# A change to a kernel

A Trainium2 kernel in Tile for eight cores. Each change is traced through the code before it is run; then its result is given, and at the end why.

## The inputs

From the reference program:

~~~python
D_MODEL = 1024
BATCH = 1
SEQ = 512
DEPTH = 2
DEC_BATCH = 1
DEC_SEQ = 512
PAST_LEN = 128
N_META = 16
N_MIXERS = 2
N_GDN_LAYERS = (DEPTH + 1) // 2
N_MLA_LAYERS = DEPTH // 2
NORM_EPS = 1e-6
GDN_HEADS = 8
GDN_DK = 128
GDN_DV = 256
GDN_CONV = 5
GDN_CHUNK = 64
GDN_QK_WIDTH = GDN_HEADS * GDN_DK
GDN_V_WIDTH = GDN_HEADS * GDN_DV
GDN_CONV_CH = 2 * GDN_QK_WIDTH + GDN_V_WIDTH
GDN_IN = GDN_CONV_CH + GDN_V_WIDTH + 4 * GDN_HEADS
MLA_HEADS = 16
MLA_Q_LORA = 512
MLA_KV_LORA = 256
MLA_NOPE = 128
MLA_ROPE = 64
MLA_DQK = MLA_NOPE + MLA_ROPE
MLA_DV = 128
MLA_V_WIDTH = MLA_HEADS * MLA_DV
MLA_IN = MLA_Q_LORA + MLA_KV_LORA + MLA_ROPE + MLA_V_WIDTH
ROPE_THETA = 10000.0
Q_BLOCK = 128
kernel_name = 'hybrid_gdn_mla_bidir_encoder'
_drawn_inputs = setup_float32
def setup_float32(seed: int = 0) -> dict:
    key = jax.random.key(0)
    ks = jax.random.split(key, 20)
    f32 = jnp.float32
    def nrm(k, shape, scale):
        return jax.random.normal(k, shape, f32) * scale
    def gain(k, shape):
        return 1.0 + 0.02 * jax.random.normal(k, shape, f32)
    dt = jnp.exp(jax.random.uniform(ks[6], (N_GDN_LAYERS, 2, GDN_HEADS), f32,
                                    math.log(0.001), math.log(0.1)))
    dt_bias = dt + jnp.log(-jnp.expm1(-dt))
    a_log = jnp.log(jax.random.uniform(ks[5], (N_GDN_LAYERS, 2, GDN_HEADS), f32, 1.0, 16.0))
    return {
        'x_prompt': nrm(ks[0], (BATCH, SEQ, D_MODEL), 1.0),
        'x_sample': nrm(ks[1], (DEC_BATCH, DEC_SEQ, D_MODEL), 1.0),
        'meta_tokens': nrm(ks[2], (N_META, D_MODEL), 1.0),
        'ln_g': gain(ks[3], (DEPTH, D_MODEL)),
        'gdn_w_in': nrm(ks[4], (N_GDN_LAYERS, D_MODEL, GDN_IN), D_MODEL ** -0.5),
        'gdn_conv_w': nrm(ks[7], (N_GDN_LAYERS, GDN_CONV, GDN_CONV_CH), GDN_CONV ** -0.5),
        'gdn_a_log': a_log,
        'gdn_dt_bias': dt_bias,
        'gdn_o_norm_g': gain(ks[8], (N_GDN_LAYERS, GDN_DV)),
        'gdn_w_out': nrm(ks[9], (N_GDN_LAYERS, GDN_V_WIDTH, D_MODEL), GDN_V_WIDTH ** -0.5),
        'mla_w_in': nrm(ks[10], (N_MLA_LAYERS, D_MODEL, MLA_IN), D_MODEL ** -0.5),
        'mla_q_norm_g': gain(ks[11], (N_MLA_LAYERS, MLA_Q_LORA)),
        'mla_kv_norm_g': gain(ks[12], (N_MLA_LAYERS, MLA_KV_LORA)),
        'mla_w_uq': nrm(ks[13], (N_MLA_LAYERS, MLA_Q_LORA, MLA_HEADS * MLA_DQK), MLA_Q_LORA ** -0.5),
        'mla_w_ukv': nrm(ks[14], (N_MLA_LAYERS, MLA_KV_LORA, MLA_HEADS * (MLA_NOPE + MLA_DV)), MLA_KV_LORA ** -0.5),
        'mla_qk_q_g': gain(ks[15], (N_MLA_LAYERS, MLA_DQK)),
        'mla_qk_k_g': gain(ks[16], (N_MLA_LAYERS, MLA_DQK)),
        'mla_w_out': nrm(ks[17], (N_MLA_LAYERS, MLA_V_WIDTH, D_MODEL), MLA_V_WIDTH ** -0.5),
    }
def setup_float32(seed=0):
    import zlib
    import numpy as np
    out = dict(_drawn_inputs(seed))
    spreads = {}
    factors = {'ln_g': 3.461,
     'gdn_o_norm_g': 5.683,
     'mla_q_norm_g': 8.0,
     'mla_kv_norm_g': 8.0,
     'mla_qk_q_g': 8.0,
     'mla_qk_k_g': 8.0}
    for name, (base, spread) in spreads.items():
        noise = np.random.default_rng([zlib.crc32(name.encode()), seed]).standard_normal(out[name].shape)
        drawn = base * np.exp(spread * noise) if base else spread * noise
        out[name] = __import__('jax').numpy.asarray(drawn.astype(out[name].dtype))
    for name, factor in factors.items():
        out[name] = (out[name] * factor).astype(out[name].dtype)
    return out
def setup_inputs():
    return {k: jnp.asarray(v).astype(jnp.bfloat16) for k, v in setup_float32(0).items()}
~~~

## The kernel

This version passes the check below. Parts that the changes do not touch are left out, as marked.

~~~python
import math
import numpy as np
import concourse.bass as bass
from concourse import mybir
from concourse.kernels.custom_comms import mesh
F16 = mybir.dt.float16
BF16 = mybir.dt.bfloat16
F32 = mybir.dt.float32
ACT = mybir.ActivationFunctionType
OP = mybir.AluOpType
AX = mybir.AxisListType
GROUPS = [list(range(8))]
ALL8 = ("core_a", "core_b", "hbm")
EPS = 1e-6
SLOTS = {
    "win": 0,
    "wo": 0,
    "hT0": 12288,
    "hT1": 20480,
    "wuq_b": 28672,
    "cvw": 31744,
    "gg": 31744,
    "dg": 32768,
    "wz": 32768,
    "fr0": 32768,
    "g0": 37888,
    "pre0": 37888,
    "on0": 37888,
    "mt": 39936,
    "so0": 40448,
    "fr1": 40960,
    "junk": 41984,
    "pre1": 42144,
    "xg": 44032,
    "hn0": 46080,
    "qkv0": 46400,
    "mg": 48128,
    "y2": 49152,
    "mn": 50176,
    "vtok0": 50624,
    "h20": 51200,
    "hsend0": 52224,
    "h21": 52224,
    "At0": 53184,
    "hsend1": 53248,
    "fs": 53248,
    "cvc": 54272,
    "st0": 54368,
    "stm": 54400,
    "Af00": 55744,
    "Af01": 58304,
    "Af02": 60864,
    "zs0": 63424,
    "gsc": 63424,
    "wba": 64576,
    "gsel": 65088,
    "gtmp0": 65248,
    "gtmp1": 65344,
    "gtmp2": 65440,
    "wmi": 65536,
    "gtmp3": 65536,
    "qkn0": 65536,
    "gtmp4": 65632,
    "onehot": 65728,
    "alog": 65760,
    "dtb": 65792,
    "na": 65824,
    "wkv_b": 67648,
    "hmT": 69696,
    "Uc0": 71744,
    "ktok0": 73664,
    "kbg00": 74944,
    "kbg01": 76224,
    "kk0": 77504,
    "qkv1": 78848,
    "PT": 78848,
    "lnq": 83072,
    "vrow": 87296,
    "S16_00": 87296,
    "so1": 87296,
    "cr0": 89088,
    "S16_01": 89856,
    "vn00": 92416,
    "kd00": 94976,
    "pmeta": 96256,
    "At1": 96480,
    "cr1": 96480,
    "Af10": 99040,
    "qkn1": 101600,
    "Dc0": 101600,
    "dec00": 102880,
    "xT": 103872,
    "dec01": 103904,
    "eg00": 104928,
    "eg01": 105952,
    "T640": 106976,
    "vtok1": 108096,
    "lnr": 108096,
    "ktok1": 110656,
    "X640": 110656,
    "Dt0": 111680,
    "c16": 112320,
    "Af11": 116512,
    "ze": 116512,
    "Af12": 119072,
    "prob": 120608,
    "zs1": 121632,
    "wuq": 123776,
    "X320": 126848,
    "S16_10": 126848,
    "qn0": 126848,
    "S16_11": 129408,
    "qn1": 129920,
    "vn01": 131968,
    "on1": 131968,
    "sqq": 132992,
    "vn10": 134528,
    "v160": 136064,
    "vn11": 137088,
    "v161": 138624,
    "kbg10": 139648,
    "ec": 140928,
    "rope": 141184,
    "sq": 143296,
    "h11": 143296,
    "rrq": 145408,
    "krz0": 145408,
    "ysend0": 147520,
    "kd01": 149632,
    "ysend1": 149632,
    "krz1": 149632,
    "yr0": 151744,
    "atn00": 153856,
    "yr1": 153856,
    "atn01": 155136,
    "h10": 155968,
    "Tf00": 156416,
    "Tf01": 157696,
    "hg": 158080,
    "qg00": 158976,
    "Uc1": 160192,
    "kn0": 160192,
    "kbg11": 162112,
    "kn1": 162304,
    "kd10": 163392,
    "sqk": 164416,
    "kd11": 164672,
    "kk1": 165952,
    "kg": 166528,
    "atn10": 167232,
    "atn11": 168512,
    "rr": 168640,
    "Tf10": 169792,
    "ckv": 170752,
    "Tf11": 171072,
    "X321": 172352,
    "x": 172864,
    "mo": 174912,
    "wkv": 176960,
    "wT00": 179008,
    "zr0": 179008,
    "wT01": 180288,
    "zr1": 181056,
    "wT10": 181568,
    "wT11": 182848,
    "z20": 183104,
    "Dc1": 184128,
    "z21": 185152,
    "qg01": 185408,
    "qg10": 186464,
    "osend0": 187200,
    "qg11": 187520,
    "dec10": 188576,
    "osend1": 189248,
    "dec11": 189600,
    "Dt1": 190624,
    "orc0": 191296,
    "orc1": 193344,
    "hn10": 195392,
    "eg10": 196448,
    "hn11": 196448,
    "sqh": 197504,
    "rs2": 198560,
    "eg11": 199616,
    "kpe": 199616,
    "T641": 200640,
    "sqp": 200672,
    "X641": 201664,
    "kr": 201728,
    "junk2": 202688,
    "kr2": 202784,
    "beta": 203200,
    "gl": 203296,
    "g16": 203392,
    "decm": 203456,
# ... lines 196 to 206 left out
    "vc": 209984,
    "c32": 210080,
    "rq0": 210144,
    "rq1": 210208,
}
def input_shard_spec():
    return {
        "x_prompt": (None, ALL8, None),
        "x_sample": (None, ALL8, None),
        "gdn_a_log": (None, None, ALL8),
        "gdn_dt_bias": (None, None, ALL8),
        "mla_w_uq": (None, None, ALL8),
        "mla_w_ukv": (None, None, ALL8),
    }
class Lazy:
    def __init__(self, make):
        self.make, self.made = make, {}
    def __getitem__(self, i):
        if i not in self.made:
            self.made[i] = self.make(i)
        return self.made[i]
def _const16():
# ... lines 229 to 240 left out
        ring = (t[:, None] // m == t[None, :] // m) & (t[:, None] // w != t[None, :] // w)
# ... lines 242 to 244 left out
    c["identc"] = np.tile(np.eye(32), (4, 1))
# ... lines 246 to 266 left out
def _rope_tables():
    pos = np.concatenate([16 + np.arange(512).reshape(8, 64), np.arange(16).reshape(8, 2)], 1).reshape(-1).astype(np.float32)
    inv = (10000.0 ** (-np.arange(0, 64, 2, dtype=np.float32) / 64)).astype(np.float32)
    ang = pos[None, :] * inv[:, None]
    cos = np.tile(np.cos(ang), (4, 1))
    sin = np.tile(np.sin(ang), (4, 1))
    return np.concatenate([cos, sin], 1).astype(np.float16)
def _const32():
    c = np.zeros((128, 16), np.float32)
    c[:, 0] = EPS
    c[:, 1] = math.log(128.0 ** -0.5)
    c[:, 2] = math.log(192.0 ** -0.5)
    c[:, 3] = 1.0
    c[:, 4:12] = 1.0
    c[:16, 12] = 1.0
    return c
def kernel(tc, ins, outs):
    from contextlib import ExitStack
    with ExitStack() as st:
        _build(tc, ins, outs, st)
def _build(tc, ins, outs, st):
    nc = tc.nc
    V, S, P, T = nc.vector, nc.scalar, nc.gpsimd, nc.tensor
# ... lines 290 to 292 left out
    def sb(name, shape, dt=F16, bufs=None, tag=None):
        return pool.tile(shape, dt, name=name, tag=tag or name, bufs=bufs or 1, offset=SLOTS[tag or name])
    def ps1(name, shape, dt=F32, b=0):
        if b == "w":
            return pp.tile(shape, dt, name=name, tag="w", bufs=2, offset=12288)
        return pp.tile(shape, dt, name=name, tag=f"g{b}", bufs=4, offset=8192 * b)
    nosync = mybir.DependencyInfo(mybir.DependencyClass.NoSync, mybir.DependencyReason.DATA)
    epoch = {"load": None, "users": []}
    def table(name):
        load = S.preload_act_table_set(name)
        for u in epoch["users"]:
            tc.add_manual_dep(load.ins, u.ins.name, nosync, reason="table order")
        epoch["load"], epoch["users"] = load, []
    marks = {}
    def act(out, in_, f, **kw):
        ins = marks["act"] = S.activation(out=out, in_=in_, func=f, **kw)
        if f in (ACT.Silu, ACT.Exp, ACT.Ln):
            tc.add_manual_dep(ins.ins, epoch["load"].ins.name, nosync, reason="table order")
            epoch["users"].append(ins)
        return ins
    pe = {"last": None, "after": None}
    def behind(ins, prev):
        tc.add_manual_dep(ins.ins, prev.ins.name, nosync, reason="engine order")
        return ins
    def mm(out, l, r, start=True, stop=True):
        pe["last"] = T.matmul(out, l, r, start=start, stop=stop)
        if pe["after"] is not None:
            tc.add_manual_dep(pe["last"].ins, pe["after"].ins.name, nosync, reason="engine order")
        return pe["last"]
    def tt(out, a, b, op=OP.mult, eng=None):
        return (eng or V).tensor_tensor(out, a, b, op)
    def ts(out, a, s, eng=None):
        if eng is P:
            return P.tensor_scalar(out, a, s, 1.0, OP.mult, OP.mult)
        return V.tensor_scalar(out, a, s, None, OP.mult)
    def stt(out, a, s, b, op0=OP.mult, op1=OP.mult):
        return V.scalar_tensor_tensor(out, a, s, b, op0, op1)
    LNEXP, SILU = "natural_log_exp_and_others", "silu_and_others"
# ... lines 331 to 336 left out
    c32d = nc.inline_tensor(_const32(), name="own_c32")
    c32 = sb("c32", [128, 16], F32)
    adma(out=c32[:], in_=c32d[:, :])
    c16n, coff = _const16()
    c16d = nc.inline_tensor(c16n, name="own_c16")
    c16 = sb("c16", [128, c16n.shape[1]], F16)
    dma(out=c16[:, 0:128], in_=c16d[:, 0:128])
    def K(name, r=slice(0, 128), c=None):
        o, w = coff[name]
        if c is None:
            return c16[r, o:o + w]
        return c16[r, o + c.start:o + c.stop]
    mt = sb("mt", [16, 1024], BF16)
    dma(out=mt[:], in_=ins["meta_tokens"][:, :])
    eps = c32[:, 0:1]
    ident = K("ident")
    ident_b = sb("ident_b", [128, 128], BF16)
# ... lines 354 to 374 left out
    def late_loads():
        def dma(**kw):
            return behind(nc.sync.dma_start(**kw), lead)
        nc.sync.dma_start(out=win[:, :, 256:512], in_=wsrc[:, bass.ds(pid * 256 + 2048, 256)].rearrange("(k p) c -> p k c", p=128))
        lead = nc.sync.dma_start(out=win[:, :, 512:768], in_=wsrc[:, bass.ds(pid * 256 + 4096, 256)].rearrange("(k p) c -> p k c", p=128))
# ... lines 380 to 399 left out
    def load_wmi():
        wmi = sb("wmi", [128, 8, 832], BF16)
        for i in range(2):
            dma(out=wmi[:, 4 * i:4 * i + 4, :], in_=wmsrc[:, 4 * i:4 * i + 4, 0:832])
        return wmi
    table("natural_log_exp_and_others")
    junk = sb("junk", [128, 1024], BF16)
    st0 = sb("st0", [128, 4], F32)
    xg = sb("xg", [128, 1024], F16)
    act(junk[:], x[:], ACT.Square, accum_out=st0[:, 0:1])
    tt(xg[:], x[:], g0[:])
    act(st0[:, 1:2], st0[:, 0:1], ACT.Ln, scale=1.0 / 1024, bias=eps)
    act(st0[:, 2:3], st0[:, 1:2], ACT.Exp, scale=-0.5)
    hn0 = sb("hn0", [128, 1024], F16)
    ts(hn0[:], xg[:], st0[:, 2:3])
# ... lines 415 to 428 left out
    tt(mg[:], mt[:], g0[0:16, :])
    act(stm[:, 1:2], stm[:, 0:1], ACT.Ln, scale=1.0 / 1024, bias=eps[0:16])
    act(stm[:, 2:3], stm[:, 1:2], ACT.Exp, scale=-0.5)
    mn = sb("mn", [16, 1024], F16)
    ts(mn[:], mg[:], stm[:, 2:3])
# ... lines 434 to 447 left out
    for i in range(20):
        tap = ts(dg[:, i, :], ident, cvc[:, i // 5, i % 5:i % 5 + 1], eng=P if i % 2 else V)
        if i % 2:
            tc.add_manual_dep(tap.ins, gate.ins.name, nosync, reason="engine order")
# ... lines 452 to 459 left out
    def residual_rows():
        pt = ps1("initc", [128, 8, 128], BF16)
        for k in range(8):
            T.transpose(pt[:, k, :], x[:, 128 * k:128 * k + 128], ident_b[:])
        for b in range(2):
            (S.copy if b else V.tensor_copy)(xT[:, :, b, 0:64], pt[:].rearrange("p k (b t) -> p k b t", b=2)[:, :, b])
        pt = ps1("initd", [128, 8, 2], BF16)
        for k in range(8):
            T.transpose(pt[:, k, :], mo[:, 128 * k:128 * k + 128], ident_b[0:2, 0:2])
        for b in range(2):
            V.tensor_copy(xT[:, :, b, 64:66], pt[:])
    def vectors():
        pt = ps1("inite", [128, 20], BF16)
        T.transpose(pt[:], vrow[:], ident_b[0:20, 0:20])
        V.tensor_copy(vc[:], pt[:])
        for k in range(4):
            wq3 = wuq_b[:, k, :].rearrange("p (h c) -> p h c", h=2)
            ts(wuq[:, k, 0:256].rearrange("p (h c) -> p h c", h=2), wq3[:, :, 0:128], vc[:, 8 + k:9 + k], eng=P)
            ts(wuq[:, k, 256:384].rearrange("p (h c) -> p h c", h=2), wq3[:, :, 128:192], vc[:, 8 + k:9 + k], eng=P)
        for k in range(2):
            ts(wkv[:, k, :], wkv_b[:, k, :], vc[:, 12 + k:13 + k], eng=P)
        ts(rotq[:], K("rot"), vc[:, 17:18], eng=P)
        ts(rotk[:], K("rot"), vc[:, 19:20], eng=P)
# ... lines 483 to 485 left out
    def proj_meta(b, lo, hi):
        pm = ps1("pjma", [128, 6, 16])
        for m in range(lo, hi):
            for k in range(8):
                mm(pm[:, m, :], win[:, k, 128 * m:128 * m + 128], hmT[:, k, 0:16], k == 0, k == 7)
        V.tensor_copy(pmeta[:, lo:hi, :], pm[:, lo:hi, :])
    def proj_qkv(b, ms=(0, 1, 2, 3)):
        if ms[0] == 0:
            P.memset(pre[b][:, :, 0:2], 0.0)
            P.memset(pre[b][:, :, 530:532], 0.0)
        V.tensor_copy(pre[b][:, ms[0]:ms[-1] + 1, 2:18], pmeta[:, ms[0]:ms[-1] + 1, :])
        project(b, ms)
    def proj_z(b):
        table(SILU)
        act(zs[b][:, :, 512:528], pmeta[:, 4:6, :], ACT.Silu)
        project(b, (4, 5))
    def project(b, ms):
        for m in ms:
# ... lines 504 to 512 left out
            else:
                act(zs[b][:, m - 4, 0:512], pm[:], ACT.Silu)
    def zscale(b):
        for m in range(2):
            ts(zs[b][:, m, :], zs[b][:, m, :], vc[:, 14 + m:15 + m])
# ... lines 518 to 525 left out
    def gates():
        for u in (4, 5, 6, 7):
            gate_rows(u)
        finish_gates()
    gps = []
    def gate_rows(u):
        if not gps:
            gps.append(ps1("gata", [128, 9, 32], b=1))
        pb = gps[0]
        for u in (u,):
            for k in range(8):
                if u < 8:
                    for i in range(2):
                        mm(pb[64 * i:64 * i + 64, u, :], hTv[u // 4][:, 2 * (u % 4) + i, k, :], wba[:, k, :],
                           k == 0, k == 7)
                else:
                    mm(pb[:, u, :], hmT[:, k, :], wba[:, k, :], k == 0, k == 7)
    def finish_gates():
# ... lines 544 to 546 left out
        V.tensor_reduce(gsel[:].rearrange("p u a -> p (u a)"), gsc[:].rearrange("p u (a h) -> p (u a) h", h=8),
                        AX.X, OP.add)
        act(gt_[0][:], gsel[:, :, 0:2], ACT.Exp, scale=-1.0)
        V.tensor_scalar(gt_[1][:], gt_[0][:], 1.0, None, OP.add)
        V.reciprocal(beta[:], gt_[1][:])
        tt(gt_[2][:], gsel[:, :, 2:4], dtb[:].unsqueeze(1).to_broadcast([128, 9, 2]), OP.add)
        act(gt_[0][:], gt_[2][:], ACT.Abs)
        act(gt_[1][:], gt_[0][:], ACT.Exp, scale=-1.0)
        act(gt_[3][:], gt_[1][:], ACT.Ln, bias=c32[:, 3:4])
        stt(gt_[4][:], gt_[2][:], 0.0, gt_[3][:], OP.max, OP.add)
        act(na[:], alog[:], ACT.Exp)
        V.tensor_scalar(na[:], na[:], -1.0, None, OP.mult)
        tt(gt_[0][:], gt_[4][:], na[:].unsqueeze(1).to_broadcast([128, 9, 2]))
        tt(gl[:], gt_[0][:].rearrange("p u d -> p d u"), c32[:, 4:13].unsqueeze(1).to_broadcast([128, 2, 9]))
        V.tensor_copy(g16[:], gl[:])
        pc = ps1("gatb", [128, 2, 3, 9], b=1)
        for d, mats in enumerate((("le", "gt", "ones"), ("ge", "lt", "ones"))):
            for i, nm in enumerate(mats):
                mm(pc[:, d, i, :], K(nm), g16[:, d, :])
        act(ec[:], pc[:], ACT.Exp)
    decm = sb("decm", [16, 2, 16], F16)
    egm = sb("egm", [128, 2, 16], F16)
    DM = (("gt", "le", "negf"), ("lt", "ge", "negb"))
    def gsplit(d, u, rows):
        g = sb("gg", [128, 128], F16, bufs=4, tag="gg")
        ts(g[0:rows, 0:rows], K(DM[d][0], slice(0, rows), slice(0, rows)), gl[0:rows, d, u:u + 1], eng=V if u % 2 else P)
        return g
    def meta_decay():
        pd = ps1("mdca", [128, 64], b=1)
        s16 = slice(0, 16)
        for d in range(2):
            g = gsplit(d, 8, 16)
            mm(pd[0:16, 16 * d:16 * d + 16], K("ident", s16, s16), K(DM[d][2], s16, s16), True, False)
            mm(pd[0:16, 16 * d:16 * d + 16], g[0:16, 0:16], K(DM[d][1], s16, s16), False, True)
        act(decm[:], pd[0:16, 0:32].rearrange("p (d j) -> p d j", d=2), ACT.Exp)
        pe = ps1("mdcb", [128, 2, 16], b=1)
        for d in range(2):
            mm(pe[:, d, :], g16[:, d, 8:9].to_broadcast([128, 128]), K(DM[d][1])[:, 0:16])
        act(egm[:], pe[:], ACT.Exp)
    qkv = Lazy(lambda b: sb(f"qkv{b}", [128, 4, 528]))
    qkn = Lazy(lambda b: sb(f"qkn{b}", [128, 2, 528]))
# ... lines 588 to 599 left out
    def conv(b):
        pcm = ps1("convm", [128, 4, 16], b=b)
        for m in range(4):
            pc = ps1("conva", [128, 512], b=b)
            for j in range(5):
                mm(pc[:], dg[:, 5 * m + j, :], pre[b][:, m, 16 + j:528 + j], j == 0, j == 4)
                mm(pcm[:, m, :], dg[:, 5 * m + j, :], pre[b][:, m, j:16 + j], j == 0, j == 4)
            act(qkv[b][:, m, 0:512], pc[:], ACT.Silu)
        act(qkv[b][:, :, 512:528], pcm[:], ACT.Silu)
    def unit_of(b, c):
        return 4 * b + c if c < 4 else 8
    egs = Lazy(lambda b: Lazy(lambda d: sb(f"eg{b}{d}", [128, 512])))
    def decays(b):
        for d in range(2):
            pd = ps1("preph", [128, 4, 128], b=1)
            for c in range(4):
                g = gsplit(d, unit_of(b, c), 128)
                mm(pd[:, c, :], ident, K(DM[d][2]), True, False)
                mm(pd[:, c, :], g[:], K(DM[d][1]), False, True)
            act(dec[b][d][:], pd[:], ACT.Exp)
            pe = ps1("prepi", [128, 4, 128], b=1)
            for c in range(4):
                mm(pe[:, c, :], g16[:, d, unit_of(b, c):unit_of(b, c) + 1].to_broadcast([128, 128]), K(DM[d][1]))
            eg = egs[b][d]
            act(eg[:], pe[:].rearrange("p c j -> p (c j)"), ACT.Exp)
    def masks(b):
        lo, _ = coff["lvl"]
# ... lines 627 to 638 left out
    def unit_norm(b, i, g):
# ... lines 640 to 646 left out
        rr = sb("rrq", [128, 528], F16, bufs=2, tag="rrq")
        act(ln[:, 0:512], pr[:], ACT.Ln, bias=eps)
        act(ln[:, 512:528], prm[:], ACT.Ln, bias=eps)
        if i == 0:
            act(rr[:], ln[:], ACT.Exp, scale=-0.5, bias=c32[:, 1:2])
        else:
            act(rr[:], ln[:], ACT.Exp, scale=-0.5)
        tt(qkn[b][:, i, :], qkv[b][:, i, :], rr[:])
    def prep_keys(b):
# ... lines 656 to 658 left out
        for c in range(4):
            cs = slice(128 * c, 128 * c + 128)
            mm(pkk[:, c, :], kn[:, cs], kn[:, cs])
        pmm = ps1("prepg", [128, 16], b=b)
# ... lines 663 to 671 left out
    def prep_rest(b):
# ... lines 673 to 697 left out
        for c in range(4):
            cs = slice(128 * c, 128 * c + 128)
            mm(pkq[:, c, :], kn[:, cs], qn[:, cs])
        pmm = ps1("preph", [128, 16], b=g)
# ... lines 702 to 708 left out
    Q = [slice(32 * q, 32 * q + 32) for q in range(4)]
    def inverse(b, filler=lambda: None, merge=lambda: None):
        A = [Af[b][n][:].rearrange("p d c j -> p (d c) j") for n in range(3)]
        idc = K("identc")
        def comp_u():
            return sb("Uc", [128, 10, 32], F16, bufs=3, tag=f"Uc{b}")
        def comp_d():
            return sb("Dc", [128, 10, 32], F16, bufs=2, tag=f"Dc{b}")
        def blocks(out, in_):
            for q in range(4):
                (S.copy if q % 2 else V.tensor_copy)(out[Q[q], :, Q[q]], in_[Q[q], :, :])
        def turned(full):
            px = ps1("inva", [128, 10, 32], b=b)
            for u in range(10):
                mm(px[:, u, :], full(u), idc)
            return px
        def evac(out, in_):
            S.copy(out[:, 0:5, :], in_[:, 0:5, :])
            V.tensor_copy(out[:, 5:10, :], in_[:, 5:10, :])
        def stage(Au, Dc, Dt):
# ... lines 729 to 734 left out
            U = Dt
            for _ in range(3):
# ... lines 737 to 741 left out
                U = comp_u()
# ... lines 743 to 745 left out
        Dc = comp_d()
        tt(Dc[:], px[:], idc.unsqueeze(1).to_broadcast([128, 10, 32]), OP.add)
        Dt = sb(f"Dt{b}", [128, 10, 32])
        px = ps1("invd", [128, 10, 32], b=b)
# ... lines 750 to 753 left out
        U = stage(A[1], Dc, Dt)
# ... lines 755 to 762 left out
        for d in range(2):
            F = Tf[b][d]
# ... lines 765 to 776 left out
        X = sb("X32", [128, 4, 32], F16, bufs=2, tag=f"X32{b}")
        S.mul(X[:], px[:], -1.0)
        merge()
        py = ps1("inversef", [128, 4, 32], b=b)
# ... lines 781 to 795 left out
        for d, prs in enumerate((((0, 1), (2, 3)), ((1, 0), (3, 2)))):
            F = Tf[b][d]
            for j, i in prs:
                V.tensor_copy(F[Q[j], 0:4, Q[i]], pyt[Q[j], :, :])
        lo64, hi64 = slice(0, 64), slice(64, 128)
        merge()
        px = ps1("inverseh", [128, 4, 64], b=b)
# ... lines 803 to 805 left out
        X = sb("X64", [128, 4, 64], F16, bufs=2, tag=f"X64{b}")
# ... lines 807 to 814 left out
    def solve_tail(b):
        pe["after"] = None
        for d in range(2):
            pw = ps1("inversej", [128, 4, 128], b=b)
            for c in range(4):
                mm(pw[:, c, :], kbg[b][d][:, c, :], Tf[b][d][:, c, :])
            S.mul(wT[b][d][:, 0:4, :], pw[:], -1.0)
            if d == 1:
                pw = ps1("inversek", [128, 16], b=b)
                mm(pw[:], kbg[b][d][0:16, 4, :], Tf[b][d][0:16, 4, 0:16])
                S.mul(wT[b][d][:, 4, 0:16], pw[:], -1.0)
    S16 = Lazy(lambda b: Lazy(lambda d: sb(f"S16_{b}{d}", [128, 5, 256])))
    vn = Lazy(lambda b: Lazy(lambda d: sb(f"vn{b}{d}", [128, 5, 256])))
    ORD = ((4, 0, 1, 2, 3), (3, 2, 1, 0, 4))
    def chain(b, filler=lambda n: None):
        fills = iter((2, 2, 1, 0, 2, 2, 2, 1))
        for s in range(5):
            for d in range(2):
# ... lines 833 to 835 left out
                if s:
                    filler(next(fills))
                pv = ps1("chaina", [128, 256], b=b)
                mm(pv[0:r, :], Tf[b][d][0:r, c, 0:r], vtok[b][0:r, c, :], True, s == 0)
                if s:
                    mm(pv[0:r, :], wT[b][d][:, c, 0:r], S16[b][d][:, s, :], False, True)
                if d == 0:
                    act(vn[b][d][0:r, c, :], pv[0:r, :], ACT.Identity, scale=beta[0:r, u, d:d + 1])
                else:
                    ts(vn[b][d][0:r, c, :], pv[0:r, :], beta[0:r, u, d:d + 1])
                if s < 4:
                    pu = ps1("chainb", [128, 256], b=b)
                    mm(pu[:], kd[b][d][0:r, c, :], vn[b][d][0:r, c, :])
                    if s == 0:
                        V.tensor_copy(S16[b][d][:, 1, :], pu[:])
                    else:
                        stt(S16[b][d][:, s + 1, :], S16[b][d][:, s, :], ec[:, d, 2, u:u + 1], pu[:], OP.mult, OP.add)
    ysend = Lazy(lambda b: sb(f"ysend{b}", [128, 8, 132]))
    yr = Lazy(lambda b: sb(f"yr{b}", [128, 8, 132]))
    def gout(b):
        junk2 = sb("junk2", [128, 256], BF16, bufs=1, tag="junk2")
        on = sb("on", [128, 5, 256], F16, bufs=1, tag=f"on{b}")
        so = sb("so", [128, 3, 5], F32, bufs=1, tag=f"so{b}")
        V.memset(so[:, 0, :], 1.0)
        pos = {}
        for c in (1, 2, 0, 3, 4):
            r = 128 if c < 4 else 16
            cs = slice(128 * c, 128 * c + r)
            g = c // 2
            if g not in pos:
                pos[g] = ps1("gouta", [128, 2, 256], b=b)
            po = pos[g][:, c % 2, :]
            ops = []
            for d in range(2):
                ops.append((atn[b][d][0:r, c, 0:r], vn[b][d][0:r, c, :]))
                s = ORD[d].index(c)
                if s:
                    ops.append((qg[b][d][:, cs], S16[b][d][:, s, :]))
            for i, (l, rr) in enumerate(ops):
                mm(po[0:r, :], l, rr, i == 0, i == len(ops) - 1)
            act(junk2[0:r, :], po[0:r, :], ACT.Square, accum_out=so[0:r, 0, c:c + 1])
            yield
        act(so[:, 1, :], so[:, 0, :], ACT.Ln, scale=1.0 / 256, bias=eps)
        act(so[:, 2, :], so[:, 1, :], ACT.Exp, scale=-0.5)
        for c in range(5):
            r = 128 if c < 4 else 16
            po = pos[c // 2][0:r, c % 2, :]
            if c % 2:
                act(on[0:r, c, :], po, ACT.Identity, scale=so[0:r, 2, c:c + 1])
            else:
                ts(on[0:r, c, :], po, so[0:r, 2, c:c + 1])
        pt = ps1("goutb", [128, 2, 512], F16, b=b)
        for c in range(4):
            for h in range(2):
                T.transpose(pt[:, h, 128 * c:128 * c + 128], on[:, c, 128 * h:128 * h + 128], ident)
        ptm = ps1("goutc", [128, 2, 16], F16, b=b)
        for h in range(2):
            T.transpose(ptm[:, h, :], on[0:16, 4, 128 * h:128 * h + 128], ident[0:16, 0:16])
        ysv = ysend[b][:].rearrange("p s (h t) -> p h s t", h=2)
        for h in range(2):
            tt(ysv[:, h, :, 0:64], pt[:, h, :].rearrange("p (s t) -> p s t", s=8),
               zs[b][:, h, 0:512].rearrange("p (s t) -> p s t", s=8))
            tt(ysv[:, h, :, 64:66], ptm[:, h, :].rearrange("p (s t) -> p s t", s=8),
               zs[b][:, h, 512:528].rearrange("p (s t) -> p s t", s=8))
        mesh.tile_mesh_alltoall_device(tc, yr[b][:], ysend[b][:], replica_groups=GROUPS, stream=b)
    h1 = Lazy(lambda b: sb(f"h1{b}", [128, 8, 66], F32))
    hn1 = Lazy(lambda b: sb(f"hn1{b}", [128, 8, 66]))
    csend = Lazy(lambda b: sb(f"csend{b}", [128, 7, 66]))
    cr = Lazy(lambda b: sb(f"cr{b}", [128, 8, 462]))
    zr = Lazy(lambda b: sb(f"zr{b}", [128, 16, 64]))
    z2 = Lazy(lambda b: sb(f"z2{b}", [128, 16, 64]))
    def own_out(b, wo1):
        for hf in range(2):
            po = ps1("owna", [128, 4, 66], b="w" if b else 0)
            for m in range(4):
                mc = 128 * (4 * hf + m)
                for kk in range(16):
                    mm(po[:, m, :], wo1[:, kk, mc:mc + 128], yr[b][:, kk // 2, 66 * (kk % 2):66 * (kk % 2) + 66],
                       kk == 0, kk == 15)
                if m == 3:
                    tt(h1[b][:, 4 * hf:4 * hf + 4, :], po[:], xT[:, 4 * hf:4 * hf + 4, b, :], OP.add)
                yield
    def own_rest(b, wmi):
        sq = sb("sqh", [128, 8, 66], BF16, bufs=1, tag="sqh")
        act(sq[:], h1[b][:], ACT.Square)
        pr = ps1("ownb", [128, 66], b="w" if b else 0)
        for k in range(8):
            mm(pr[:], K("ones"), sq[:, k, :], k == 0, k == 7)
        yield
        r = sb("rs1", [128, 2, 66], F32, bufs=1, tag="rs1")
        act(r[:, 0, :], pr[:], ACT.Ln, scale=1.0 / 1024, bias=eps)
        act(r[:, 1, :], r[:, 0, :], ACT.Exp, scale=-0.5)
        hg = sb("hg", [128, 8, 66], F32, bufs=1, tag="hg")
        tt(hg[:], h1[b][:], vc[:, 0:8].unsqueeze(2).to_broadcast([128, 8, 66]))
        marks["hn1", b] = tt(hn1[b][:], hg[:], r[:, 1, :].unsqueeze(1).to_broadcast([128, 8, 66]))
        pc = ps1("ownc", [128, 7, 66], b="w" if b else 0)
        for m in range(6):
            for k in range(8):
                mm(pc[:, m, :], wmi[:, k, 128 * m:128 * m + 128], hn1[b][:, k, :], k == 0, k == 7)
            yield
        for i in range(2):
            for k in range(8):
                mm(pc[64 * i:64 * i + 64, 6, :], wmi[:, k, 768:832], hn1[b][:, k, :], k == 0, k == 7)
        marks["ownc", b] = pe["last"]
        yield
        sc = sb("sqc", [128, 6, 66], BF16, bufs=1, tag="sqc")
        act(sc[:], pc[:, 0:6, :], ACT.Square)
        pr = ps1("ownd", [128, 2, 66], b="w" if b else 0)
        for k in range(4):
            mm(pr[:, 0, :], K("ones"), sc[:, k, :], k == 0, k == 3)
        for k in range(2):
            mm(pr[:, 1, :], K("ones"), sc[:, 4 + k, :], k == 0, k == 1)
        yield
        r2 = sb("rs2", [128, 2, 2, 66], F32, bufs=1, tag="rs2")
        act(r2[:, 0, 0, :], pr[:, 0, :], ACT.Ln, scale=1.0 / 512, bias=eps)
        act(r2[:, 0, 1, :], pr[:, 1, :], ACT.Ln, scale=1.0 / 256, bias=eps)
        act(r2[:, 1], r2[:, 0], ACT.Exp, scale=-0.5)
        tt(csend[b][:, 0:4, :], pc[:, 0:4, :], r2[:, 1, 0, :].unsqueeze(1).to_broadcast([128, 4, 66]))
        tt(csend[b][:, 4:6, :], pc[:, 4:6, :], r2[:, 1, 1, :].unsqueeze(1).to_broadcast([128, 2, 66]))
        V.tensor_copy(csend[b][:, 6, :], pc[:, 6, :])
        mesh.tile_mesh_allgather_device(
            tc, cr[b][:], csend[b][:].rearrange("p k t -> p (k t)"), "R p f -> S p R f", replica_groups=GROUPS, stream=b)
    def zgate(b, wz):
        for g in range(2):
            pz = ps1("zgatea", [128, 8, 64], b="w" if b or g else 0)
            for m in range(8):
                if m == 4:
                    yield
                mc = 128 * (8 * g + m)
                for k in range(8):
                    mm(pz[:, m, :], wz[:, k, mc:mc + 128], hn1[b][:, k, 0:64], k == 0, k == 7)
            gs = slice(8 * g, 8 * g + 8)
            V.tensor_scalar(zr[b][:, gs, :], pz[:], -60.0, None, OP.max)
            yield
    def zfinish(b):
        for g in range(2):
            gs = slice(8 * g, 8 * g + 8)
            ze = sb("ze", [128, 8, 64], F32, bufs=2, tag="ze")
            prev = marks["act"]
            behind(act(ze[:], zr[b][:, gs, :], ACT.Exp, scale=-1.0), prev)
            act(ze[:], ze[:], ACT.Ln, bias=c32[:, 3:4])
            act(z2[b][:, gs, :], ze[:], ACT.Exp, scale=-1.0)
            tt(z2[b][:, gs, :], z2[b][:, gs, :], zr[b][:, gs, :])
    def load_wo1():
        wo1 = sb("wo1", [128, 16, 1024], BF16, tag="wo")
        src = ins["gdn_w_out"][0].rearrange("(k p) c -> p k c", p=128)
        for i in range(4):
            dma(out=wo1[:, 4 * i:4 * i + 4, :], in_=src[:, 4 * i:4 * i + 4, :])
        return wo1
    def load_wz():
        wz = sb("wz", [128, 8, 2048], BF16)
        for i in range(4):
            dma(out=wz[:, 2 * i:2 * i + 2, :], in_=wmsrc[:, 2 * i:2 * i + 2, 832:2880])
        return wz
    def load_wo2():
        wo2 = sb("wo2", [128, 16, 1024], BF16, tag="wo")
        V.tensor_copy(wo2[0:1, 0:16:4, 0:1], cr[1][0:1, 0:4, 0:1])
        src = ins["mla_w_out"][0].rearrange("(k p) c -> p k c", p=128)
        for i in range(4):
            dma(out=wo2[:, 4 * i:4 * i + 4, :], in_=src[:, 4 * i:4 * i + 4, :])
        return wo2
    krz = Lazy(lambda b: Lazy(lambda h: sb(f"krz{h}", [128, 528], bufs=2, tag=f"krz{h}")))
    osend = Lazy(lambda b: sb(f"osend{b}", [128, 2, 8, 64]))
    orc = Lazy(lambda b: sb(f"orc{b}", [128, 2, 8, 64]))
    kn = Lazy(lambda b: sb(f"kn{b}", [128, 2, 528]))
    v16 = Lazy(lambda b: sb(f"v16{b}", [128, 5, 256]))
    qn = Lazy(lambda b: sb(f"qn{b}", [128, 3, 512]))
    rq = Lazy(lambda b: sb(f"rq{b}", [128, 2, 4, 2], F32))
    def gathered(b):
        return cr[b][:].rearrange("p r (k t) -> p r k t", k=7)
    def keys(b):
        g = "w" if b else 0
        P.memset(krz[b][0][64:128, :], 0.0)
        P.memset(krz[b][1][0:64, :], 0.0)
        crv = gathered(b)
        halves = [(slice(264 * i, 264 * i + 264), slice(4 * i, 4 * i + 4)) for i in range(2)]
        kpe = sb("kpe", [128, 528], F16, bufs=1, tag="kpe")
        cp = V.tensor_copy(kpe[:].rearrange("p (r t) -> p r t", r=8), crv[:, :, 6, :])
        if b:
            marks["wo2"] = load_wo2()
        sqp = sb("sqp", [128, 528], BF16, bufs=1, tag="sqp")
        tt(sqp[:], kpe[:], kpe[:])
        sqk = sb("sqk", [128, 2, 528], BF16, bufs=1, tag="sqk")
        kg = sb("kg", [128, 2, 528], F16, bufs=1, tag="kg")
        for h in range(2):
            for cs, rs in halves:
                pk = ps1("keysa", [128, 264], b=g)
                for k in range(2):
                    mm(pk[:].rearrange("p (r t) -> p r t", r=4), wkv[:, k, 256 * h:256 * h + 128], crv[:, rs, 4 + k, :],
                       k == 0, k == 1)
                act(sqk[:, h, cs], pk[:], ACT.Square)
                act(kg[:, h, cs], pk[:], ACT.Identity, scale=vc[:, 18:19])
        marks["keysa", b] = pe["last"]
        yield
        kr = sb("kr", [128, 528], F16, bufs=1, tag="kr")
        kr2 = sb("kr2", [128, 528], F16, bufs=1, tag="kr2")
        stt(kr[:], kpe[:], vc[:, 19:20], cos)
        for cs, rs in halves:
            prot = ps1("keysb", [128, 264], b=g)
            mm(prot[:], rotk[:], kpe[:, cs])
            tt(kr2[:, cs], prot[:], sin[:, cs])
        tt(kr[:], kr[:], kr2[:], OP.add)
        yield
        ln = sb("lnr", [128, 2, 528], F32, bufs=1, tag="lnr")
        rr = sb("rr", [128, 2, 528], F16, bufs=1, tag="rr")
        for h in range(2):
            for cs, rs in halves:
                pr = ps1("keysc", [128, 264], b=g)
                mm(pr[:], K("ones"), sqk[:, h, cs], True, False)
                mm(pr[:], K("selk"), sqp[:, cs], False, True)
                act(ln[:, h, cs], pr[:], ACT.Ln, scale=1.0 / 192, bias=eps)
            act(rr[:, h, :], ln[:, h, :], ACT.Exp, scale=-0.5)
            tt(kn[b][:, h, :], kg[:, h, :], rr[:, h, :])
            hs = slice(64 * h, 64 * h + 64)
            tt(krz[b][h][hs, :], kr[hs, :], rr[hs, h, :])
            yield
    def queries(b):
        g = "w" if b else 0
        crv = gathered(b)
        qv = [a[:].rearrange("p (r t) -> p r t", r=8)[:, :, 0:64] for a in (cos, sin)]
        sqq = []
        for m in (0, 2, 1):
            pq = ps1("qrya", [128, 512], b=g)
            for k in range(4):
                mm(pq[:].rearrange("p (r t) -> p r t", r=8), wuq[:, k, 128 * m:128 * m + 128], crv[:, :, k, 0:64],
                   k == 0, k == 3)
            s = sb("sqq", [128, 512], BF16, bufs=3, tag="sqq")
            act(s[:], pq[:], ACT.Square)
            sqq.append((m, s))
            q = qn[b][:, m, :]
            if m < 2:
                act(q, pq[:], ACT.Identity, scale=vc[:, 16:17])
            else:
                qr = sb("qr", [128, 512], F16, bufs=1, tag="qr")
                S.copy(qr[:], pq[:])
                yield
                pr = ps1("qryb", [128, 512], b=g)
                mm(pr[:], rotq[:], qr[:])
                q2 = sb("q2", [128, 512], F16, bufs=1, tag="q2")
                q3, r3 = (a.rearrange("p (r t) -> p r t", r=8) for a in (q, qr[:]))
                stt(q3, r3, vc[:, 17:18], qv[0])
                tt(q2[:].rearrange("p (r t) -> p r t", r=8), pr[:].rearrange("p (r t) -> p r t", r=8), qv[1])
                tt(q, q, q2[:], OP.add)
            yield
        pss = ps1("qryc", [128, 4, 2], b=g)
        for t in range(4):
            for n, (i, s) in enumerate(sqq):
                mm(pss[:, t, :], s[:, 128 * t:128 * t + 128], K("hsel", c=slice(2 * i, 2 * i + 2)), n == 0, n == 2)
        act(rq[b][:, 0], pss[:], ACT.Ln, scale=1.0 / 192, bias=eps)
        act(rq[b][:, 1], rq[b][:, 0], ACT.Exp, scale=-0.5, bias=c32[:, 2:3])
        yield
    def values(b):
        g = "w" if b else 0
        ckv = sb("ckv", [128, 2, 528], F16, bufs=1, tag="ckv")
        for k in range(2):
            cp = V.tensor_copy(ckv[:, k, :].rearrange("p (r t) -> p r t", r=8), gathered(b)[:, :, 4 + k, :])
        wv = wkv[:].rearrange("p k (h c) -> p k h c", h=2)
        for c in range(5):
            r = 128 if c < 4 else 16
            pv = ps1("vala", [128, 2, 128], b=g)
            for k in range(2):
                mm(pv[0:r], ckv[:, k, 128 * c:128 * c + r], wv[:, k, :, 128:256], k == 0, k == 1)
            (S.copy if c % 2 or b == 0 else V.tensor_copy)(v16[b][0:r, c, :], pv[0:r].rearrange("p h c -> p (h c)"))
        yield
    def scores(b, h):
        PT = sb("PT", [128, 5, 512], F16, bufs=2, tag="PT")
        sm = sb("sm", [128, 4, 4], F32, bufs=2, tag="sm")
        for t in range(4):
            yield
            qs = slice(128 * t, 128 * t + 128)
            pS = pp.tile([128, 528], F32, name="scorea", tag="sc", bufs=2, offset=0)
            cuts = (slice(0, 512), slice(512, 528))
            for s in cuts:
                mm(pS[:, s], qn[b][:, h, qs], kn[b][:, h, s], True, False)
            for s in cuts:
                mm(pS[:, s], qn[b][:, 2, qs], krz[b][h][:, s], False, True)
            V.tensor_reduce(sm[:, t, 0:1], pS[:], AX.X, OP.max)
            V.tensor_scalar(sm[:, t, 1:2], sm[:, t, 0:1], rq[b][:, 1, t, h:h + 1], -1.0, OP.mult, OP.mult)
            pr = sb("prob", [128, 528], F16, bufs=3, tag="prob")
            act(pr[:], pS[:], ACT.Exp, scale=rq[b][:, 1, t, h:h + 1], bias=sm[:, t, 1:2], accum_out=sm[:, t, 2:3])
            V.reciprocal(sm[:, t, 3:4], sm[:, t, 2:3])
            ts(pr[:], pr[:], sm[:, t, 3:4])
            pT = pp.tile([128, 5, 128], F16, name="scoreb", tag="pt", bufs=2, offset=8192)
            for c in range(4):
                T.transpose(pT[:, c, :], pr[:, 128 * c:128 * c + 128], ident)
            T.transpose(pT[0:16, 4, :], pr[:, 512:528], ident)
            (S.copy if t % 2 else V.tensor_copy)(PT[:, 0:4, qs], pT[:, 0:4, :])
            S.copy(PT[0:16, 4, qs], pT[0:16, 4, :])
        yield
        po = pp.tile([128, 512], F32, name="scorec", tag="pt", bufs=2, offset=8192)
        for c in range(5):
            r = 128 if c < 4 else 16
            mm(po[:], v16[b][0:r, c, 128 * h:128 * h + 128], PT[0:r, c, :], c == 0, c == 4)
        S.copy(osend[b][:, h], po[:].rearrange("p (s t) -> p s t", s=8))
        mesh.tile_mesh_alltoall_device(tc, orc[b][:, h], osend[b][:, h], replica_groups=GROUPS, stream=(b, h))
    fr = Lazy(lambda b: sb(f"fr{b}", [128, 2, 8, 256], BF16))
    h2 = Lazy(lambda b: sb(f"h2{b}", [128, 8, 64], BF16))
    def final(b, h, wo2):
        y2 = sb("y2", [128, 8, 64], F16, bufs=2, tag="y2")
        tt(y2[:], orc[b][:, h], z2[b][:].rearrange("p (r h) t -> p h r t", h=2)[:, h])
        ov = outs[b][0].rearrange("(r t) c -> t r c", t=64)
        for hf in range(2):
            ms = slice(4 * hf, 4 * hf + 4)
            po = ps1("finala", [128, 4, 64], b="w")
            for m in range(4):
                mc = 128 * (4 * hf + m)
                for r in range(8):
                    mm(po[:, m, :], wo2[:, 2 * r + h, mc:mc + 128], y2[:, r, :], r == 0, r == 7)
            if h == 0:
                tt(h1[b][:, ms, 0:64], po[:], h1[b][:, ms, 0:64], OP.add)
                yield
                continue
            tt(h2[b][:, ms, :], po[:], h1[b][:, ms, 0:64], OP.add)
            pf = ps1("finalb", [128, 256], BF16, b="w")
            for m in range(4):
                T.transpose(pf[64 * (m // 2):64 * (m // 2) + 64, 128 * (m % 2):128 * (m % 2) + 128],
                            h2[b][:, 4 * hf + m, :], ident_b[:])
            fs = sb("fs", [128, 256], BF16, bufs=2, tag="fs")
            V.tensor_copy(fs[:], pf[:])
            mesh.tile_mesh_allgather_device(
                tc, fr[b][:, hf], fs[:], "R p f -> S p R f", replica_groups=GROUPS, stream=(b, hf))
            for j in range(2):
                co = 512 * hf + 256 * j
                (dma if j else adma)(out=ov[:, :, co:co + 256], in_=fr[b][64 * j:64 * j + 64, hf])
            yield
    proj_meta(0, 0, 2)
    for u in (8, 0, 1, 2, 3):
        gate_rows(u)
    proj_qkv(0, (0, 1))
    gates()
    proj_meta(0, 2, 6)
    proj_qkv(0, (2, 3))
    meta_decay()
    decays(0)
    masks(0)
    decays(1)
    proj_z(0)
    conv(0)
    vectors()
    zscale(0)
    table(LNEXP)
    def run(gen):
        for _ in gen:
            pass
    prep_keys(0)
    proj_qkv(1, (0, 1))
    run(inverse(0))
    prep_rest(0)
    masks(1)
    proj_qkv(1, (2, 3))
    proj_z(1)
    conv(1)
    zscale(1)
    table(LNEXP)
    prep_keys(1)
    solve_tail(0)
    residual_rows()
    queue = [None]
    def filler(n=1):
        if n:
            pe["after"] = None
            for _ in range(n):
                next(queue[0], None)
            pe["after"] = pe["last"]
    def merge():
        if queue[1] is None:
            pe["after"] = None
            run(queue[0])
            queue[1] = True
            prep_rest(1)
            queue[0] = own_all(0)
        filler()
    def own_all(b):
        yield from own_out(b, wo1)
        yield from own_rest(b, wmi)
    wmi = load_wmi()
    wo1 = load_wo1()
    inv = inverse(1, filler, merge)
    next(inv)
    chain(0)
    queue = [gout(0), None]
    run(inv)
    pe["after"] = None
    wz = load_wz()
    solve_tail(1)
    chain(1, filler)
    pe["after"] = None
    run(queue[0])
    def then(gen):
        next(gen, None)
        pe["after"] = pe["last"]
    run(gout(1))
    zg = zgate(0, wz)
    next(zg)
    next(zg)
    ks, qs = keys(0), queries(0)
    for gen in (ks, ks, qs):
        next(gen)
    own = own_out(1, wo1)
    for i in range(8):
        pe["after"] = None
        then(own)
        if i in (2, 4):
            next(ks if i == 2 else qs)
    next(qs)
    pe["after"] = None
    rest = own_rest(1, wmi)
    then(rest)
    next(qs)
    pe["after"] = None
    for _ in range(8):
        next(rest)
    pe["after"] = pe["last"]
    next(qs)
    first = scores(0, 0)
    next(first)
    next(first)
    pe["after"] = None
    run(rest)
    pe["after"] = pe["last"]
    next(ks)
    next(first)
    run(values(0))
    next(first)
    next(zg)
    next(zg)
    pe["after"] = None
    ks, qs, vs = keys(1), queries(1), values(1)
    next(ks)
    wo2 = marks["wo2"]
    pe["after"] = marks["keysa", 1]
    next(first)
    next(ks)
    run(first)
    second = scores(0, 1)
    next(second)
    for gens in ((qs,), (ks, qs, qs), (ks, qs), (qs, vs)):
        next(second)
        for gen in gens:
            next(gen)
    run(second)
    pe["after"] = None
    third = scores(1, 0)
    next(third)
    zfinish(0)
    zg = zgate(1, wz)
    for _ in range(4):
        then(third)
        next(zg)
    fin = final(0, 0, wo2)
    then(fin)
    run(fin)
    run(third)
    fourth = scores(1, 1)
    next(fourth)
    next(fourth)
    zfinish(1)
    pe["after"] = None
    run(final(0, 1, wo2))
    then(fourth)
    run(fourth)
    pe["after"] = pe["last"]
    run(final(1, 0, wo2))
    pe["after"] = pe["last"]
    run(final(1, 1, wo2))
~~~

## The check

Each version is built for the chip and then run in the instruction-level simulator with its race detector on. The run must end, and the outputs must be finite and agree with the reference within bounds. A version can fail by a data race, a semaphore race, a deadlock, NaN or inf, wrong values, a read of memory that it has not written, or a refusal by the build. The simulator fills memory that was never written with NaN and refuses most reads of bytes that still belong to an earlier tile. Tile gives a tile its slot at its first write; tiles of one tag take their slots in the order in which the code first writes them, while other ready work may be reordered; a deadlock over slots is found when the kernel is built. The race detector takes semaphore waits and drains, with what follows from them, as order. Queue order serves between TensorE's matmuls and transposes, except in the row-tile case below; on another engine it does not order a compute instruction's write after an earlier compute instruction's read, whatever the distance. It also counts as data races, when nothing orders them, two engines on one PSUM bank and 32-partition quadrant, reads included; two matmuls from different row tiles of one tiling mode into one bank and quadrant; and two Pool instructions in which different Q7 cores both read or both write the same 16 partitions, the cores being counted from each operand's start partition. A wait on an engine's compute instruction covers its earlier compute instructions. Most reads of SBUF or PSUM bytes last written under another tensor's name are refused, padding included.

## Change 1, to the kernel above

~~~diff
--- before.py
+++ after.py
@@ -22,28 +22,23 @@
     "gg": 31744,
     "dg": 32768,
     "wz": 32768,
-    "fr0": 32768,
+    "fr1": 32768,
     "g0": 37888,
     "pre0": 37888,
     "on0": 37888,
     "mt": 39936,
     "so0": 40448,
-    "fr1": 40960,
     "junk": 41984,
     "pre1": 42144,
     "xg": 44032,
     "hn0": 46080,
     "qkv0": 46400,
     "mg": 48128,
-    "y2": 49152,
     "mn": 50176,
     "vtok0": 50624,
-    "h20": 51200,
     "hsend0": 52224,
-    "h21": 52224,
     "At0": 53184,
     "hsend1": 53248,
-    "fs": 53248,
     "cvc": 54272,
     "st0": 54368,
     "stm": 54400,
@@ -60,6 +55,7 @@
     "wmi": 65536,
     "gtmp3": 65536,
     "qkn0": 65536,
+    "fr0": 65536,
     "gtmp4": 65632,
     "onehot": 65728,
     "alog": 65760,
@@ -69,9 +65,13 @@
     "hmT": 69696,
     "Uc0": 71744,
     "ktok0": 73664,
+    "y2": 73728,
     "kbg00": 74944,
+    "h20": 75776,
     "kbg01": 76224,
+    "h21": 76800,
     "kk0": 77504,
+    "fs": 77824,
     "qkv1": 78848,
     "PT": 78848,
     "lnq": 83072,
@@ -965,17 +965,19 @@
                 for k in range(8):
                     mm(pz[:, m, :], wz[:, k, mc:mc + 128], hn1[b][:, k, 0:64], k == 0, k == 7)
             gs = slice(8 * g, 8 * g + 8)
-            V.tensor_scalar(zr[b][:, gs, :], pz[:], -60.0, None, OP.max)
+            if b:
+                V.tensor_copy(zr[b][:, gs, :], pz[:])
+            else:
+                V.tensor_scalar(zr[b][:, gs, :], pz[:], -60.0, None, OP.max)
             yield
-    def zfinish(b):
-        for g in range(2):
-            gs = slice(8 * g, 8 * g + 8)
-            ze = sb("ze", [128, 8, 64], F32, bufs=2, tag="ze")
-            prev = marks["act"]
-            behind(act(ze[:], zr[b][:, gs, :], ACT.Exp, scale=-1.0), prev)
-            act(ze[:], ze[:], ACT.Ln, bias=c32[:, 3:4])
-            act(z2[b][:, gs, :], ze[:], ACT.Exp, scale=-1.0)
-            tt(z2[b][:, gs, :], z2[b][:, gs, :], zr[b][:, gs, :])
+    def zfinish(g):
+        gs = slice(8 * g, 8 * g + 8)
+        ze = sb("ze", [128, 8, 64], F32, bufs=2, tag="ze")
+        prev = marks["act"]
+        behind(act(ze[:], zr[0][:, gs, :], ACT.Exp, scale=-1.0), prev)
+        act(ze[:], ze[:], ACT.Ln, bias=c32[:, 3:4])
+        act(z2[0][:, gs, :], ze[:], ACT.Exp, scale=-1.0)
+        tt(z2[0][:, gs, :], z2[0][:, gs, :], zr[0][:, gs, :])
     def load_wo1():
         wo1 = sb("wo1", [128, 16, 1024], BF16, tag="wo")
         src = ins["gdn_w_out"][0].rearrange("(k p) c -> p k c", p=128)
@@ -1242,6 +1244,7 @@
     rest = own_rest(1, wmi)
     then(rest)
     next(qs)
+    zfinish(0)
     pe["after"] = None
     for _ in range(8):
         next(rest)
@@ -1256,7 +1259,6 @@
     next(ks)
     next(first)
     run(values(0))
-    next(first)
     next(zg)
     next(zg)
     pe["after"] = None
@@ -1265,6 +1267,7 @@
     wo2 = marks["wo2"]
     pe["after"] = marks["keysa", 1]
     next(first)
+    zfinish(1)
     next(ks)
     run(first)
     second = scores(0, 1)
@@ -1276,23 +1279,34 @@
     run(second)
     pe["after"] = None
     third = scores(1, 0)
+    fin = final(0, 0, wo2)
     next(third)
-    zfinish(0)
-    zg = zgate(1, wz)
-    for _ in range(4):
-        then(third)
-        next(zg)
-    fin = final(0, 0, wo2)
+    then(third)
+    then(third)
+    then(fin)
+    then(third)
     then(fin)
     run(fin)
     run(third)
     fourth = scores(1, 1)
     next(fourth)
-    next(fourth)
-    zfinish(1)
-    pe["after"] = None
-    run(final(0, 1, wo2))
     then(fourth)
+    fin = final(0, 1, wo2)
+    then(fin)
+    then(fourth)
+    then(fin)
+    run(fin)
+    zg = zgate(1, wz)
+    next(zg)
+    then(zg)
+    then(fourth)
+    next(zg)
+    then(zg)
+    then(fourth)
+    table(SILU)
+    for g in range(2):
+        gs = slice(8 * g, 8 * g + 8)
+        act(z2[1][:, gs, :], zr[1][:, gs, :], ACT.Silu)
     run(fourth)
     pe["after"] = pe["last"]
     run(final(1, 0, wo2))
~~~

### Trace

**Step 1. Hunks in order.**
- `SLOTS`, first hunks: `fr1` goes from 40960 to 32768, `fr0` from 32768 to 65536, `y2` to 73728, `h20` to 75776, `h21` to 76800 and `fs` to 77824.
- `zgate`: for `b` = 1 the clamp becomes a plain `V.tensor_copy` from PSUM to `zr[1]`.
- `zfinish` takes a half index `g`, works only on `zr[0]` and `z2[0]`, and uses tag `ze`.
- The driver calls `zfinish(0)` after the fourth `next(qs)` and `zfinish(1)` after `next(ks)` of `keys(1)` and one `next(first)`. One `next(first)` is removed.
- The tail interleaves `third` with `final(0,0)` and `fourth` with `final(0,1)`, then runs `zgate(1)`, then `table(SILU)` and two Silu activations into `z2[1]`.

**Step 2. The new addresses.** Sizes per partition:
- `fr0` is 2·8·256·2 = 8192, so 65536 to 73728.
- `y2` is 2 × 1024, so 73728 to 75776.
- `h20` and `h21` are 1024 each, ending at 77824.
- `fs` is 2 × 512, ending at 78848.

These do not overlap each other, and `PT` starts at 78848. All lie inside `wmi`, 65536 + 8·832·2 = 78848. Is anything else live there late? The other residents (`qkn0`, `hmT`, `Uc0`, `ktok0`, `kbg00`, `kbg01`, `kk0`, `wkv_b`, the gate scratch) share bytes with `wmi` and come before it.

The last `wmi` reads are the matmuls of `own_rest(1)`, closed out by `run(rest)`. The first new tile, `y2`, is written by `tt(y2[:], orc[b][:, h], ...)`, which needs `first`'s all-to-all and is traced later than `run(rest)`. Tile's release of `wmi` gates that slot.

**Step 3. `wz` lives longer.** It spans 32768 to 65536, and `zgate(1, wz)` now follows `final(0,1)`. Does any tile of `final(0,*)` still sit in it? `y2`, `h20`, `fs` and `fr0` have all moved out. `fr1`, 32768 to 40960, is first written by the gather in `final(1, 1, wo2)`, after every `zgate(1)` matmul. `wo2` ends at exactly 32768. The residency is consistent.

**Step 4. `z2[0]` and `ze` written earlier.** `z20` is 183104 to 185152, over `wT11` (182848 to 184128) and `Dc1` (184128 to 185408). Are they done? `wT11` is last read in `chain(1, filler)` and `Dc1` belongs to `inverse(1)`; both come before `zgate(0)` starts. `ze` is 2 × 2048 from 116512, ending at 120608 where `prob` begins; it covers `Af11` and part of `Af12`, which the inverse of batch 1 uses. Both tiles take freed bytes, under waits Tile makes.

**Step 5. Is each half of `zr[0]` written before its `zfinish`?** `zgate` yields at `m == 4` and after the evacuation, four yields in all. The first two `next(zg)` finish `g` = 0, writing `zr[0][:, 0:8]`; they precede `keys(0)`. `zfinish(0)` comes later and reads only 0:8. The other two `next(zg)` follow `run(values(0))` and write 8:16; `zfinish(1)` comes after them. `final(0,0)` reads from both halves of `z2[0]` later still. The writes precede the reads.

**Step 6. Count of `first`.** A `scores` generator needs one `next` to reach t = 0, four more for t = 0 to 3, and one for the product. `first` gets two nexts (t = 0 done), one after `next(ks)` (t = 1), one after `keys(1)` starts (t = 2), and `run(first)` does t = 3 and the product. `v16[0]` comes from `run(values(0))`, earlier. Five queries steps have finished `rq[0]` before t = 0. `krz` has two buffers, so the memsets of `keys(1)` do not claim batch 0's tile. The removal only delays t = 2.

**Step 7. Count of `third` and `final(0,0)`.** `next`, `then`, `then` bring `third` through t = 1; then `fin` half 0, `third` t = 2, `fin` half 1, `run(fin)`, `run(third)` with t = 3 and the product. `final(0,0)` waits on the all-to-all of `first`, whose send is traced before. `pe["after"]` always points to an earlier matmul, so no edge points forward. `final`'s PSUM is tag `w` with two slots (12288 up), apart from `sc` at 0 and `pt` at 8192; each `po` is consumed before its yield.

**Step 8. Count of `fourth`, and the activation table.** Could an Exp of `fourth` fall behind `table(SILU)`? Nexts: one `next`, `then` before `final(0,1)` (t = 0), `then` between its halves (t = 1), `then` after the first half of `zgate(1)` (t = 2), `then` after the second (t = 3). So all four Exps are traced before `table(SILU)`, and `tc.add_manual_dep(load.ins, u.ins.name, ...)` places the load behind every recorded user. The Silu calls depend on the new load. What follows is `S.copy` plus `final(1,*)`, which uses no activation; the Trainium skill's ScalarE page says cheap functions such as copy are in every set. No Exp meets the wrong table.

**Step 9. Values of `z2[1]`.** The four `zg` calls (`next`, `then`, `next`, `then`) write all 16 rows of `zr[1]`. Silu(x) is x·sigmoid(x), which the old Exp, Ln, Exp, multiply chain computed. The clamp at -60 protected Exp of -x from overflow in that chain; with Silu it is not needed, and `project` already applies Silu straight to PSUM values. `zr` in fp16 holds values of spread about 3.5. `z2[1]` is whole before `final(1,0)` reads it. `tensor_copy` from PSUM to SBUF fp16 on VectorE is legal.

**Step 10. `zgate(1)` inputs and PSUM.** `hn1[1]` is 196448 to 197504; among the printed slots only `eg10` (earlier) shares it. `pz` is 8·64·4 = 2048, one bank of tag `w`, and its two parts run back to back. `zr1` (181056 to 183104) overlaps only the `wT` tiles.

**Step 11. Collectives.** Per stream the order is the former one: all-to-all (0,0), (0,1), (1,0), then the gathers of `final(0,1)`, then all-to-all (1,1), then the gathers of `final(1,1)`. Could the gather of `fr0` wait for something behind it? Its slot needs only `wmi`'s release, long before. `fr1` needs `wz`'s release, from matmuls of `zgate(1)` that wait on `hn1[1]` and, through `pe["after"]`, on earlier matmuls. The bodies of the mesh calls are not printed.

**Step 12. Stale bytes.** Each `fs` is filled by `V.tensor_copy(fs[:], pf[:])`, with `pf` covered by four transposes over two partition halves. `h2` is read by the half just written, and `y2` is written whole. `fr0` is read per `hf` after its gather. No byte of `wmi` is read under a new name.

**Step 13. Weighing.** No fault was found. The riskiest access is the write of `y2`, `fs` and especially the peers' writes of `fr0` over `wmi`; `run(rest)` before `first`'s product, with Tile's slot release, closes it. Next is the Silu table switch, closed by the fifth step of `fourth`. The forecast is that the version passes.

Verdict before the run: it passes the check (chance of passing: 88 in 100).

### Result

The version passed the check.

## Why change 1 passed

A near version deadlocked:

~~~text
concourse.bass_interp.DeadlockException: Deadlock detected!
Tile fr0_3283 (needed by I-3285, InstRemoteDMABroadcastHostgenTriggerAnt from custom_comms/mesh.py::135) is waiting for a slot of tag 'fr0' (without tag= or offset=, a tile's tag is its name) of pool 'sb' (bufs=1); live tiles on the bytes of that tag's free slots: wz_1882.
Tile y2_3094 (needed by I-3095, InstTensorTensor from kernel.py::323) is waiting for a slot of tag 'y2' (without tag= or offset=, a tile's tag is its name) of pool 'sb' (bufs=2); live tiles on the bytes of that tag's free slots: wz_1882.
[cut]
~~~

From that version to this one:

~~~diff
--- before.py
+++ after.py
@@ -23,5 +23,5 @@
     "dg": 32768,
     "wz": 32768,
-    "fr0": 32768,
+    "fr1": 32768,
     "g0": 37888,
     "pre0": 37888,
@@ -29,5 +29,4 @@
     "mt": 39936,
     "so0": 40448,
-    "fr1": 40960,
     "junk": 41984,
     "pre1": 42144,
@@ -36,13 +35,9 @@
     "qkv0": 46400,
     "mg": 48128,
-    "y2": 49152,
     "mn": 50176,
     "vtok0": 50624,
-    "h20": 51200,
     "hsend0": 52224,
-    "h21": 52224,
     "At0": 53184,
     "hsend1": 53248,
-    "fs": 53248,
     "cvc": 54272,
     "st0": 54368,
@@ -61,4 +56,5 @@
     "gtmp3": 65536,
     "qkn0": 65536,
+    "fr0": 65536,
     "gtmp4": 65632,
     "onehot": 65728,
@@ -70,7 +66,11 @@
     "Uc0": 71744,
     "ktok0": 73664,
+    "y2": 73728,
     "kbg00": 74944,
+    "h20": 75776,
     "kbg01": 76224,
+    "h21": 76800,
     "kk0": 77504,
+    "fs": 77824,
     "qkv1": 78848,
     "PT": 78848,
~~~

The place most likely to break is the life of `wz`. The change moves `zgate(1, wz)` behind `final(0, 0, wo2)` and `final(0, 1, wo2)`, so `wz` (32768 to 65536) stays live while batch 0's final tiles are first written. What keeps this right is the new `SLOTS` entries: `fr0` 65536, `y2` 73728, `h20` 75776, `h21` 76800, `fs` 77824, ending at 78848. That is the range of `wmi`, whose last reads are traced in the seventh `next(rest)` of `for _ in range(8):`, before `run(rest)`.

The near version kept `"fr0": 32768` and `"y2": 49152`, both inside `wz`. Its message says `y2_3094` and `fr0_3283` wait for slots whose bytes hold live `wz_1882`. `wz` frees only after the `zgate(1)` matmuls; by the code these stand behind `final`'s, through `pe["after"]` and the first-write order of tag `w`. `final`'s matmuls need `y2`. The message is cut, but the return edge is in the printed code: the second `then(fin)` of `final(0, 1, wo2)` sets `pe["after"]` to that call's last matmul, and `mm` puts each matmul of `zgate(1)` behind it. A tile gets its slot only once earlier holders of the bytes are released; that rule is Tile's, and the message shows it at work.

In the original kernel the old addresses were safe because `zgate(1, wz)` was traced before `fin = final(0, 0, wo2)`. `fr1` may keep the bytes of `wz`, since it is first written in `final(1, 1, wo2)`.

The trace in hindsight. Steps 2 and 3 decided it: the new tiles fit `wmi`'s 65536 to 78848, and only `fr1`, used after all of `zgate(1)`, lies in `wz`. Two sentences of the trace are false, and neither touches the verdict. Step 6 says that the removal only delays t = 2, but t = 3 moves as well: it was traced before the second `next(ks)` of `keys(1)` and is now in `run(first)`. Step 2 has the `wmi` matmuls closed out by `run(rest)`, but the last of them are traced in the seventh `next(rest)` of the loop, and `run(rest)` issues no matmul. The other recounts agree: `first` reaches t = 2 before `run(first)`, `fourth` has done t = 3 before `table(SILU)`, and `wz` ends at 65536.

Step 11 notes that the mesh bodies are not printed, yet step 13 calls the "peers' writes" closed by the local slot release; that part rested on unseen code. The pass settles in the simulator that the build finds no slot cycle, that peers' writes race with nothing there, and that Silu without the clamp stays within bounds. It settles nothing for the chip.

To carry over. When a change moves the last reader of a large tile later, check each tile that takes its bytes after it: its first write must not be something that last reader waits for.
